# A change to a kernel

A Trainium2 kernel in raw Bass. Each change is traced through the code before it is run; then its result is given, and at the end why.

## The inputs

From the reference program:

~~~python
D_MODEL = 1024
BATCH = 1
SEQ = 1024
DEPTH = 4
DEC_BATCH = 1
DEC_SEQ = 32
PAST_LEN = 512
CHUNK = 64
N_MIXERS = 3
Q_BLOCK = 128
EPS = 1e-6
NEG = -1e30
MIX_W = D_MODEL
MEM_TOKENS = 256
MEM_HEADS = 4
MEM_HEAD_DIM = 64
MEM_W = MEM_HEADS * MEM_HEAD_DIM
BRANCH_W = MIX_W - MEM_W
GATE_W = MIX_W
A_HEADS = 12
A_HEAD_DIM = 64
A_BAND_CHUNKS = 8
A_PAST_ROWS = A_BAND_CHUNKS * CHUNK
A_REL_CLIP = 128
B_HEADS = 6
B_HEAD_DIM = 64
B_V_DIM = 2 * B_HEAD_DIM
C_HEADS = 12
C_NOPE = 64
C_ROPE = 32
C_V = 64
C_Q_LORA = 384
C_KV_LORA = 256
ROPE_BASE = 10000.0
N_A = (DEPTH + 2) // 3
N_B = (DEPTH + 1) // 3
N_C = DEPTH // 3
IN_A = 3 * A_HEADS * A_HEAD_DIM + MEM_W + GATE_W
IN_B = 2 * B_HEADS * 2 * B_HEAD_DIM + B_HEADS * B_V_DIM + MEM_W + GATE_W
IN_C = C_Q_LORA + C_KV_LORA + C_ROPE + MEM_W + GATE_W
kernel_name = "hybrid_chunk_stream_encoder_step"
~~~

The reference program's inputs, by name, type and shape:

~~~text
x_prompt: float32 [1, 1024, 1024]
x_sample: float32 [1, 32, 1024]
cache_a_k: float32 [2, 1, 512, 12, 64]
cache_a_v: float32 [2, 1, 512, 12, 64]
cache_b_k: float32 [1, 1, 512, 6, 2, 64]
cache_b_v: float32 [1, 1, 512, 6, 128]
cache_c_lat: float32 [1, 1, 512, 256]
cache_c_rope: float32 [1, 1, 512, 32]
cache_mem_k: float32 [4, 1, 256, 4, 64]
cache_mem_v: float32 [4, 1, 256, 4, 64]
mem_prompt: float32 [1, 256, 1024]
norm_g: float32 [4, 1024]
final_g: float32 [1024]
mem_norm_g: float32 [4, 1024]
w_mem_kv: float32 [4, 1024, 512]
w_out: float32 [4, 1024, 1024]
w_in_a: float32 [2, 1024, 3584]
rel_bias_a: float32 [2, 257, 12]
w_in_b: float32 [1, 1024, 3584]
lambda_b: float32 [1, 4, 64]
subln_g_b: float32 [1, 128]
w_in_c: float32 [1, 1024, 1952]
q_norm_g_c: float32 [1, 384]
kv_norm_g_c: float32 [1, 256]
w_uq_c: float32 [1, 384, 1152]
w_ukv_c: float32 [1, 256, 1536]
~~~

## The kernel

This version passes the check below. Parts that the changes do not touch are left out, as marked.

~~~python
import math
from contextlib import ExitStack
import numpy as np
import concourse.bass as bass
from concourse import mybir
F32 = mybir.dt.float32
F32R = mybir.dt.float32r
ALU = mybir.AluOpType
ACT = mybir.ActivationFunctionType
D = 1024
KT = D // 128
SEQ, DEC, PAST = 1024, 32, 512
TOK = SEQ + DEC
KEYS = TOK + PAST
MEMT = 256
CHUNK_TOK = TOK // 3
CHUNK_KEY = KEYS // 4
DEPTH, CHUNK = 4, 64
BAND = 640
EPS = 1e-6
NEG = -1e30
Q_LORA, KV_LORA, ROPE = 384, 256, 32
SCALE_64 = 64.0 ** -0.5
SCALE_C = 96.0 ** -0.5
KINDS = "ABCA"
LAM_INIT = 0.8 - 0.6 * math.exp(-0.3 * 1)
PASSES = ((0, 0), (0, 1), (1, 0))
PV_PASSES = ((0, 0), (1, 0), (0, 1))
G_NORM, G_FINAL, G_MEM, G_SUB, G_Q, G_KV = 0, 32, 40, 72, 73, 76
N_GAINS = 78
PROB = 4928
class Tile:
    def __init__(self, q0, rows, segs, bias0):
        self.q0, self.rows, self.segs, self.bias0 = q0, rows, segs, bias0
        self.width = segs[-1][1] + segs[-1][2]
class Chunk:
    def __init__(self, cells, rects, mults):
        self.cells, self.rects, self.mults = cells, rects, mults
class Unit:
    def __init__(self, job, g, tiles, chunks, q0, qn):
        self.job, self.g, self.tiles, self.chunks = job, g, tiles, chunks
        self.q0, self.qn = q0, qn
        self.size = 2 * sum(t.width for t in tiles)
        self.decoded = g == 4
class Job:
    def __init__(self, n, kind, layer, index, tile):
        self.n, self.kind, self.layer, self.index, self.tile = n, kind, layer, index, tile
        self.v_turned, self.sides = [], {}
        self.units = units_of(self)
class Side:
    def __init__(self, n, weight, k_tiles, what, a, cols, dst, job, chunk, chunks, bank):
        self.n, self.weight, self.k_tiles, self.what = n, weight, k_tiles, what
        self.a, self.cols, self.dst, self.job = a, cols, dst, job
        self.chunk, self.chunks, self.bank = chunk, chunks, bank
        self.before = None
def key_segments(first, count):
    return [(first + a, a, min(512, count - a)) for a in range(0, count, 512)]
def token_chunks(total, size):
    return [(a, min(size, total - a)) for a in range(0, total, size)]
# ... lines 60 to 73 left out
    both = [b for b in range(spans[0][0], spans[1][1]) if all(x <= b < y for x, y in spans)]
    alone = [[b for b in range(x, y) if b not in both] for x, y in spans]
    column = lambda b, t: 128 * (b - spans[t][0])
    chunks = []
    if kind == "B":
        listed = [(b, (0, 1)) for b in both] + [(b, (t,)) for t in range(2) for b in alone[t]]
# ... lines 80 to 100 left out
    for cells, mults in chunks:
        rects = []
        for at in sorted(x[5] for x in cells):
# ... lines 104 to 110 left out
    kind = job.kind
# ... lines 112 to 117 left out
    cells, mults = [], []
    for i, (b, n) in enumerate(keys):
        for lane in range(lanes):
# ... lines 121 to 126 left out
    tiles = [Tile(SEQ, DEC, segs, 384 if kind == "B" else 0)]
    return Unit(job, 4, tiles, [Chunk(cells, rects, mults)], SEQ, DEC)
def units_of(job):
    out = []
    for g in (0, 1, 2, 3) if job.kind == "M" else (1, 2, 0, 3):
        tiles, spans = prompt_tiles(job.kind, g)
        out.append(Unit(job, g, tiles, prompt_chunks(job.kind, spans), 256 * g, 256))
    return out + [decoded_unit(job)]
V_TURNS = {"M": [(0, [0, 128, 256, 384], 128)]}
V_TURNS["A"] = V_TURNS["B"] = [(0, [0, 128, 256, 384], 128), (4, [512, 640, 768, 896], 128), (12, [SEQ], DEC)]
V_TURNS["C"] = V_TURNS["A"] + [(8, [TOK, TOK + 128, TOK + 256, TOK + 384], 128)]
THIRDS, QUARTERS, KEY_QUARTERS = (token_chunks(TOK, CHUNK_TOK), token_chunks(TOK, TOK // 4),
                                  token_chunks(KEYS, CHUNK_KEY))
OPERANDS = {
# ... lines 141 to 145 left out
BESIDE = {"M": (0, 1, 1, 0, 0), "A": (2, 1, 3, 2, 1), "B": (2, 1, 3, 2, 1), "C": (3, 3, 5, 3, 1)}
AHEAD = {"M": 1, "A": 0, "B": 0, "C": 0}
OUT_ORDER = (6, 7, 0, 1, 2, 3, 4, 5)
OUT_EARLY = (6,)
# ... lines 150 to 164 left out
    def phase(self, name, **more):
        more["before"] = dict(turns=self.n_turns, scores=self.n_scores, unit=self.unit_done,
                              side=self.sides[-1] if self.sides else None)
        self.order.append(("phase", self.n_phases, name, more))
        self.n_phases += 1
    def weight(self, source, index, k_tiles, late=False):
        n = len(self.weights)
        self.weights.append((source, index, k_tiles, late))
        return n
    def used(self, *weights):
        for w in weights:
            if w + 2 < len(self.weights) and not self.weights[w + 2][3]:
                self.split(w + 2)
    def split(self, n):
        self.order.append(("wsplit", n))
        if n + 2 < len(self.weights) and not self.weights[n + 2][3]:
            self.order.append(("wload", n + 2))
    def job(self, kind, layer, index, tile):
        j = Job(len(self.jobs), kind, layer, index, tile)
        j.before = self.jobs[-1] if self.jobs else None
        j.stored_before = self.stored
        if kind in "AB":
# ... lines 187 to 202 left out
    def side(self, weight, k_tiles, what, a, cols, dst, job, chunk, chunks, bank):
        s = Side(len(self.sides), weight, k_tiles, what, a, cols, dst, job, chunk, chunks, bank)
        s.before, s.unit_before = self.bank_held[bank], self.unit_done
        self.bank_held[bank] = s
        self.sides.append(s)
        return s
    def operand_sides(self, job, bank_of):
        out = []
        for what, kt, chunks in OPERANDS[job.kind]:
            w = job.operand_weights[what]
            job.sides[what] = [self.side(w, kt, what, a, n, None, job, c, len(chunks), bank_of(len(out) + c))
                               for c, (a, n) in enumerate(chunks)]
            out += job.sides[what]
        return out
    def part(self, s, part, parts):
        self.order.append(("part", s, part, parts))
        if part == parts - 1 and s.chunk == s.chunks - 1 and s.what != "mem":
            if s.what in ("k", "v"):
                self.order.append((s.what + "store", s.job))
            self.last_side[s.weight] = s
            self.used(s.weight)
    def scores(self, u, t):
        tile = u.tiles[t]
        n = self.n_scores
        self.n_scores += 1
        banks = (0, 1) if tile.width > 512 else (t % 2,)
        found = [self.score_bank[b] for b in banks if self.score_bank[b] is not None]
        for b in banks:
            self.score_bank[b] = n
        tile.n, tile.after, tile.at = n, max(found) if found else None, 512 * banks[0]
        self.order.append(("S", u, t))
    def times_v(self, u, c):
        if c == 0:
            u.o_before = self.bank_held[0]
            self.bank_held[0] = u
        self.order.append(("pv", u, c))
    def turn(self, u, c):
        u.chunks[c].a, u.chunks[c].p = self.n_turns, self.n_pairs
        self.n_turns += 1
        self.n_pairs += 1
        self.order.append(("turn", u, c))
    def v_turn(self, job, v):
        job.v_turned.append(self.n_turns)
        self.n_turns += 1
        self.order.append(("vt", job, v))
    def memory(self, layer, t):
        self.part(self.side(None, KT, "mem", 0, MEMT, 4 * layer + t, None, t, 4, t % 2), 0, 1)
    def sum_of_squares(self, u):
        u.sum_turn = self.n_turns
        self.sum_turns[self.n_turns] = u
        self.n_turns += 1
        self.order.append(("bsum", u))
    def stream(self, jobs, late=()):
        order = self.order
        first = jobs[0]
# ... lines 258 to 268 left out
        if first.kind in "AB":
            order.append(("vconv", first))
        order += [("N", units[0], 0), ("N", units[0], 1)]
        listed = []
# ... lines 273 to 292 left out
        last = self.unit_done = units[-1]
# ... lines 294 to 300 left out
        job, n = u.job, len(u.chunks)
        at = job.units.index(u)
# ... lines 303 to 370 left out
    for layer, kind in enumerate(KINDS):
# ... lines 372 to 408 left out
    for layer, x in enumerate(layers):
        kind = x["kind"]
# ... lines 411 to 478 left out
    def __init__(self, sem):
        self.sem, self.value, self.final, self.values = sem, 0, 0, {}
    def mark(self, *key, by=1):
        self.value += by
        self.values[key] = self.value
        return self.sem
    def upto(self, *key):
        return self.sem, self.values.get(key, 0) if not self.final else self.values[key]
    def all(self):
        return self.sem, self.final
class Counting:
    def __getattr__(self, name):
        return self
    def __call__(self, *args, **more):
        return self
def encoder(nc, x_in, mem_in, w8, wc_q, wc_kv, gains_in, lambda_in, rel_in, kcache, vcache, lat_cache,
# ... lines 495 to 498 left out
    def sbuf(name, free, dtype=F32, at=None):
        size = 4 * int(np.prod(free))
        where = place[0] if at is None else at
        if at is None:
            place[0] += -(-size // 32) * 32
        return nc.alloc_sbuf_tensor_at(name, [128, *free], dtype, offset=where)
    h_at = place[0]
    h_flat = sbuf("h_split", [2 * KT * TOK], F32R)
    y_sb = sbuf("y_sb", [KT, TOK])
# ... lines 508 to 520 left out
    mem_rstd = sbuf("mem_rstd", [MEMT], F32, at=qkv_at + 32 * KT * 128 + 16 * MEMT)
    assert qkv_at + 32 * KT * 128 + 20 * MEMT <= place[0]
    raw = [sbuf("raw0", [KEYS]), sbuf("raw1", [KEYS])]
    c_cache = sbuf("c_cache", [2, PAST], at=place[0])
    mem_x = sbuf("mem_x", [KT, MEMT], F32, at=place[0])
    mem_lo = sbuf("mem_lo", [KT, MEMT], F32R, at=place[0])
    mem_hi = sbuf("mem_hi", [KT, MEMT], F32R, at=place[0] + 4 * KT * MEMT)
    prob = sbuf("prob", [PROB])
    qo_at = place[0]
    qo_sp = sbuf("q_odd_split", [2, TOK], F32R)
    q_raw = sbuf("q_raw", [TOK], at=qo_at)
    b_squares = sbuf("b_squares", [2, 256], at=qo_at + 4 * TOK)
    b_rstd = sbuf("b_rstd", [2, 256], at=qo_at + 4 * TOK + 2048)
    lam = sbuf("lam", [256], at=place[0])
    v_cache = sbuf("v_cache", [4, 128], at=place[0])
    rope_sb = sbuf("rope_sb", [TOK])
    rstd_sb = sbuf("rstd", [TOK], at=place[0])
    pt = sbuf("pt_split", [2, 2, 512], F32R)
    bias = sbuf("bias", [2 * BAND])
    ident = sbuf("ident", [128])
    ones = sbuf("ones", [128])
    gains = sbuf("gains", [N_GAINS])
    slopes = sbuf("slopes", [6])
    recip = sbuf("recip", [256])
    stat = sbuf("stat", [40])
# ... lines 546 to 552 left out
    cq_v = h_flat[:, cq_at:cq_at + 6 * TOK].rearrange("p (s k t) -> p s k t", s=2, k=3)
    ko_at = cq_at + 6 * TOK
    ko_v = h_flat[:, ko_at:ko_at + 2 * KEYS].rearrange("p (s t) -> p s t", s=2)
    qe_raw = sbuf("q_even_raw", [TOK], F32, at=h_at + 4 * (ko_at + 2 * KEYS))
    split_v = lambda x: x.rearrange("p (b l d) -> p b l d", l=2, d=64)
    v_lo = split_v(v_flat[:, 0:13 * 128])
    v_hi = v_flat[:, 13 * 128:].rearrange("p (b l d) -> p b l d", l=2, d=128)
    vb_sp = v_flat[:, 0:2 * 13 * 128].rearrange("p (s b d) -> p s b d", s=2, b=13)
    cached_v = v_cache[:, :, :].rearrange("p b (l d) -> p b l d", l=2)
    def halves_of_v(kind, rows, block, n):
        if kind == "B":
            return [split_v(v_flat[0:rows, 128 * (13 * x + block):128 * (13 * x + block + n)]) for x in range(2)]
        return v_hi[0:rows, block:block + n, :, 0:64], v_lo[0:rows, block:block + n]
    pairs = lambda x: x.rearrange("p (a b) -> p a b", a=2)
    rope_v = pairs(rope_sb[:, :])
    qo_raw = w_rest[:, 4:6, Q_LORA:Q_LORA + TOK // 2]
    ko_raw = w_rest[:, 0:4, Q_LORA:Q_LORA + CHUNK_KEY]
    rstd = rstd_sb[:, :]
    s_ps = [ctx.enter_context(nc.psum_tensor(f"scores{i}", [128, 1024], F32)) for i in range(2)]
    t_ps = [ctx.enter_context(nc.psum_tensor(f"turned{i}", [128, 512], F32)) for i in range(2)]
    acc = [ctx.enter_context(nc.psum_tensor(f"acc{i}", [128, 512], F32)) for i in range(2)]
    pair_banks = [s_ps[i // 2][:, 512 * (i % 2):512 * (i % 2) + 512] for i in range(4)] + [t[:, :] for t in t_ps]
    signals = []
    def signal(name):
        signals.append(Signal(ctx.enter_context(nc.semaphore(name))))
        return signals[-1]
    consts_loaded = signal("consts_loaded")
    ones_set, lam_dots, lam_exps, lam_set = (signal(n) for n in ("ones_set", "lam_dots", "lam_exps", "lam_set"))
    mem_loaded, rstd_stored = signal("mem_loaded"), signal("rstd_stored")
    mw_loaded = [signal(f"mw_loaded{i}") for i in range(4)]
    mw_hi_made, mw_lo_made = signal("mw_hi_made"), signal("mw_lo_made")
    mem_normed, mem_hi_made, mem_lo_made = signal("mem_normed"), signal("mem_hi_made"), signal("mem_lo_made")
    w_loaded = [signal(f"w_loaded{i}") for i in range(2)]
    whi_made, wlo_made = signal("whi_made"), signal("wlo_made")
    side_ready, side_read, side_turned = signal("side_ready"), signal("side_read"), signal("side_turned")
    pair_ready, pair_read = signal("pair_ready"), signal("pair_read")
    operand_hi, operand_lo = signal("operand_hi"), signal("operand_lo")
    vcached_hi, vcached_lo = signal("vcached_hi"), signal("vcached_lo")
    turned, turned_hi, turned_lo = signal("turned"), signal("turned_hi"), signal("turned_lo")
    pv_done, o_gated, o_read = signal("pv_done"), signal("o_gated"), signal("o_read")
    scores_ready, scores_biased = signal("scores_ready"), signal("scores_biased")
    exps_ready, recips_ready, lam_recips = signal("exps_ready"), signal("recips_ready"), signal("lam_recips")
    sums_squared = signal("sums_squared")
    probs_ready = signal("probs_ready")
    sums_logged, sum_recips = signal("sums_logged"), signal("sum_recips")
    kcache_loaded, vcache_loaded, bias_loaded = signal("kcache_loaded"), signal("vcache_loaded"), signal("bias_loaded")
    bias_made = signal("bias_made")
    k_stored, v_stored = signal("k_stored"), signal("v_stored")
    b_squared, b_summed, b_logged, b_rooted = (signal(n) for n in ("b_squared", "b_summed", "b_logged", "b_rooted"))
    b_normed = signal("b_normed")
    squared, summed, logged, rooted = signal("squared"), signal("summed"), signal("logged"), signal("rooted")
    x_squared, x_summed = [signal(f"x_squared{i}") for i in range(2)], signal("x_summed")
    out_sq_added = signal("out_sq_added")
    normed, normed_hi, normed_lo = signal("normed"), signal("normed_hi"), signal("normed_lo")
# ... lines 607 to 610 left out
    memkv_stored, rotated = signal("memkv_stored"), signal("rotated")
    latcache_loaded, rope_loaded, latcache_hi, latcache_lo = (
        signal(n) for n in ("latcache_loaded", "rope_loaded", "latcache_hi", "latcache_lo"))
    keys_roped = signal("keys_roped")
    plan = course()
    out_tile = {w: (m["layer"], f) for t in plan.order if t[0] == "phase" and t[2] == "out"
                for m in (t[3],) for f, w in enumerate(m["weights"])}
# ... lines 618 to 634 left out
    def norm_slot(n):
        return raw[n % 2][:, 0:TOK], 2
    def key_parts(job, part):
        if job.kind == "M":
            return (slice(0, 256), slice(0, 2 * MEMT)) if part == 0 else (slice(256, TOK), None)
        return (slice(0, 512), slice(0, 512)) if part == 0 else (slice(512, TOK), slice(512, KEYS))
# ... lines 641 to 654 left out
    def moving(s):
        if s.what == "mem":
            return lambda x, k: (mem_hi, mem_lo)[x][:, k, :]
        src = cq_v if s.what in ("uqe", "uqo") else lat_v if s.what in ("ck", "cv") else h_v
        return lambda x, k: src[:, x, k, s.a:s.a + s.cols]
    def stationary(s):
        if s.what == "mem":
            return mw_hi[:, s.dst % 4, :], mw_lo[:, s.dst % 4, :]
        return w_hi[:, s.weight % 2, :], w_lo[:, s.weight % 2, :]
    def stat_at(u, t):
        return 4 * (u.n % 2) + 2 * t
    def sum_square(u, t):
        at = 32 + 2 * (u.n % 4) + t
        return stat[0:u.tiles[t].rows, at:at + 1]
    def last_turn(job):
        return job.v_turned[-1]
    def sync_program(sp):
        for dst, src in ((ident[:, :], ident_in), (gains[:, :], gains_in), (slopes[:, :], slope_in),
                         (lam[:, :], lambda_in.partition_broadcast(128))):
            sp.dma_start(dst, src).then_inc(consts_loaded.mark("consts", by=16), 16)
        norm_key = None
        for item in plan.order:
# ... lines 677 to 795 left out
    def scalar_program(act):
# ... lines 797 to 860 left out
        for item in plan.order:
# ... lines 862 to 948 left out
            elif name == "turn":
# ... lines 950 to 952 left out
                if chunk.p >= 2:
                    act.wait_ge(*pv_done.upto(chunk.p - 2))
                for i, (rows, c0, n) in enumerate(chunk.rects):
                    ins = act.activation(pt[0:rows, chunk.p % 2, 0, c0:c0 + n], t_ps[chunk.a % 2][0:rows, c0:c0 + n], ACT.Copy)
                ins.then_inc(turned_hi.mark(chunk.a), 1)
            elif name == "conv":
                _, job, part = item
                if part == 0:
                    if job.kind == "M" and job.index == 0:
                        act.wait_ge(*memkv_stored.upto(job.layer))
                        act.wait_ge(*rstd_stored.upto("mem"))
                    if job.before is not None:
# ... lines 965 to 977 left out
            elif name == "vt":
# ... lines 979 to 981 left out
                if v == 0 and job.before is not None:
                    act.wait_ge(*pv_done.upto(job.before.units[-1].chunks[-1].p))
                act.wait_ge(*turned.upto(a))
                act.activation(halves_of_v(job.kind, rows, block, n)[0], split_v(t_ps[a % 2][0:rows, 0:128 * n]),
# ... lines 986 to 992 left out
            elif name == "evac" and item[1].job.kind == "C":
                u = item[1]
                act.wait_ge(*pv_done.upto(u.chunks[-1].p))
                if u.before.job.kind == "C":
                    act.wait_ge(*o_read.upto(u.before.n))
                for lane in range(2):
                    act.activation(recip[64 * lane:64 * lane + 64, 0:u.qn], acc[0][64:128, 256 * lane:256 * lane + u.qn],
                                   ACT.Ln).then_inc(sums_logged.mark(u.n), 1)
                act.wait_ge(*sums_logged.upto(u.n))
                act.activation(recip[:, 0:u.qn], recip[:, 0:u.qn], ACT.Exp, scale=-1.0).then_inc(sum_recips.mark(u.n), 1)
            elif name == "evac" and item[1].job.kind == "B":
                u = item[1]
                act.wait_ge(*pv_done.upto(u.chunks[-1].p))
                act.activation(b_squares[:, u.n % 2, 0:u.qn], acc[0][:, 0:u.qn],
                               ACT.Square).then_inc(b_squared.mark(u.n), 1)
            elif name == "bsum":
                u = item[1]
                out = b_rstd[:, u.n % 2, 0:u.qn]
                act.wait_ge(*b_summed.upto(u.n))
                act.activation(out, t_ps[u.sum_turn % 2][:, 0:u.qn], ACT.Ln, scale=1.0 / 128).then_inc(b_logged.mark(u.n), 1)
                act.wait_ge(*b_logged.upto(u.n))
                act.activation(out, out, ACT.Exp, scale=-0.5).then_inc(b_rooted.mark(u.n), 1)
            elif name == "square":
                _, layer, f = item
                act.wait_ge(*out_added.upto(layer, f, 2))
                if f == 0:
# ... lines 1019 to 1021 left out
                if f >= 2:
                    act.wait_ge(*out_sq_added.upto(layer, f - 1))
                act.activation(raw[min(f, 1)][:, 0:TOK], y_sb[:, f, :], ACT.Square).then_inc(squared.mark("out", layer, f), 1)
    def vector_program(dve):
        dve.wait_ge(*consts_loaded.upto("consts"))
# ... lines 1027 to 1033 left out
        dve.scalar_tensor_tensor(out=neg_lam, in0=small[:, 6:7], scalar=-LAM_INIT, in1=small[:, 5:6],
                                 op0=ALU.add, op1=ALU.subtract).then_inc(lam_set.mark(0), 1)
        dve.tensor_scalar(sub_gain, gains[:, G_SUB:G_SUB + 1], 1.0 - LAM_INIT, None, ALU.mult).then_inc(lam_set.mark(1), 1)
        dve.wait_ge(*lam_set.upto(1))
        norm_key = None
        last_gate = None
        def low_half_of_y(layer, k):
            dve.wait_ge(*y_hi.upto(layer, k))
            dve.tensor_tensor(h_v[:, 1, k, :], y_sb[:, k, :], h_v[:, 0, k, :].bitcast(F32),
                              ALU.subtract).then_inc(y_lo.mark(layer, k), 1)
        def rotate(key, x, dst, tmp):
            dve.tensor_tensor(tmp[64:96], x[96:128], rope_v[96:128], ALU.mult)
            dve.tensor_tensor(dst[64:96], x[64:96], rope_v[64:96], ALU.mult).then_inc(rotated.mark(*key, 1), 1)
            dve.wait_ge(*rotated.upto(*key, 1))
            dve.tensor_tensor(dst[64:96], dst[64:96], tmp[64:96], ALU.add).then_inc(rotated.mark(*key, 2), 1)
        for item in plan.order:
            name = item[0]
            if name == "phase":
                _, ph, what, more = item
                if what == "norm":
# ... lines 1054 to 1060 left out
                    for n, (tile, g, hi, _, store) in enumerate(steps):
# ... lines 1062 to 1067 left out
                        dve.scalar_tensor_tensor(out=slot, in0=tile, scalar=gains[:, g:g + 1], in1=rstd[:, 0:w],
                                                 op0=ALU.mult, op1=ALU.mult).then_inc(normed.mark(ph, n), 1)
                elif what == "latent_cache":
                    dve.wait_ge(*side_read.upto(more["before"]["side"].n))
# ... lines 1072 to 1074 left out
                elif what == "key_rope":
                    dve.wait_ge(*normed_stored[0].upto(norm_key, 0))
                    dve.wait_ge(*normed_stored[1].upto(norm_key, 1))
                    dve.wait_ge(*normed_lo.upto(norm_key, 1))
# ... lines 1079 to 1147 left out
            elif name == "bprep":
# ... lines 1149 to 1153 left out
                if job.kind == "A":
                    both = bias[:, :].rearrange("p (h k) -> p h k", h=2)
                    dve.memset(both[64:128, :, 0:CHUNK], NEG)
                    dve.memset(both[0:64, :, BAND - CHUNK:BAND], NEG).then_inc(bias_made.mark(job.n), 1)
                elif job.kind == "B":
                    dve.tensor_scalar(bias[:, 0:1024], bias[:, 0:1024], slopes[:, job.index:job.index + 1], None,
                                      ALU.mult).then_inc(bias_made.mark(job.n), 1)
            elif name == "vconv":
                job = item[1]
                dve.wait_ge(*vcache_loaded.upto(job.n))
                dve.wait_ge(*pv_done.upto(job.before.units[-1].chunks[-1].p))
                dve.tensor_copy(halves_of_v(job.kind, 128, 8, 4)[0], cached_v).then_inc(vcached_hi.mark(job.n), 1)
            elif name == "S":
# ... lines 1167 to 1183 left out
            elif name == "N" and item[1].job.kind != "C":
# ... lines 1185 to 1191 left out
                if u.job.kind != "B":
                    dve.tensor_scalar(p[0], p[0], inverse[0], None, ALU.mult)
                    dve.tensor_scalar(p[1], p[1], inverse[1], None, ALU.mult).then_inc(probs_ready.mark(tile.n), 1)
                    continue
                lam_ratio = stat[0:rows, 24 + i // 2:25 + i // 2]
                dve.tensor_scalar(lam_ratio, inverse[1], neg_lam[0:rows, :], stat[0:rows, 8 + i:9 + i],
                                  ALU.mult, ALU.mult).then_inc(lam_recips.mark(tile.n), 1)
                dve.wait_ge(*lam_recips.upto(tile.n))
                dve.scalar_tensor_tensor(out=p[0], in0=p[1], scalar=lam_ratio, in1=p[0],
                                         op0=ALU.mult, op1=ALU.add).then_inc(probs_ready.mark(tile.n), 1)
            elif name == "turn":
                _, u, c = item
                chunk = u.chunks[c]
                dve.wait_ge(*turned_hi.upto(chunk.a))
                for rows, c0, n in chunk.rects:
                    ins = dve.tensor_tensor(pt[0:rows, chunk.p % 2, 1, c0:c0 + n], t_ps[chunk.a % 2][0:rows, c0:c0 + n],
                                            pt[0:rows, chunk.p % 2, 0, c0:c0 + n].bitcast(F32), ALU.subtract)
                ins.then_inc(turned_lo.mark(chunk.a), 1)
            elif name == "vt":
                _, job, v = item
# ... lines 1212 to 1214 left out
                hi, lo = halves_of_v(job.kind, rows, block, n)
                dve.tensor_tensor(lo, split_v(t_ps[a % 2][0:rows, 0:128 * n]), hi.bitcast(F32),
                                  ALU.subtract).then_inc(turned_lo.mark(a), 1)
            elif name == "evac":
                u = item[1]
                q = slice(u.q0, u.q0 + u.qn)
                dve.wait_ge(*side_read.upto(last_gate.n))
                if u.job.kind == "B":
                    gate = y_sb[:, u.job.tile, q]
                    dve.wait_ge(*b_squared.upto(u.n))
                    dve.scalar_tensor_tensor(out=gate, in0=acc[0][:, 0:u.qn], scalar=sub_gain, in1=gate,
                                             op0=ALU.mult, op1=ALU.mult).then_inc(o_read.mark(u.n), 1)
                else:
                    if u.job.kind == "C":
                        dve.wait_ge(*sums_logged.upto(u.n))
                    else:
                        dve.wait_ge(*pv_done.upto(u.chunks[-1].p))
                    for lane in range(2):
                        gate = y_sb[64 * lane:64 * lane + 64, u.job.tile, q]
                        ins = dve.tensor_tensor(gate, acc[0][0:64, 256 * lane:256 * lane + u.qn], gate, ALU.mult)
                    ins.then_inc((o_gated if u.job.kind == "C" else o_read).mark(u.n), 1)
            elif name == "emul" and item[1].job.kind == "C":
                u = item[1]
                gate = y_sb[:, u.job.tile, u.q0:u.q0 + u.qn]
                dve.wait_ge(*o_gated.upto(u.n))
                dve.wait_ge(*sum_recips.upto(u.n))
                dve.tensor_tensor(gate, gate, recip[:, 0:u.qn], ALU.mult).then_inc(o_read.mark(u.n), 1)
            elif name == "bmul":
                u = item[1]
                gate = y_sb[:, u.job.tile, u.q0:u.q0 + u.qn]
                dve.wait_ge(*o_read.upto(u.n))
                dve.wait_ge(*b_rooted.upto(u.n))
                dve.tensor_tensor(gate, gate, b_rstd[:, u.n % 2, 0:u.qn], ALU.mult).then_inc(b_normed.mark(u.n), 1)
    def pool_program(pool):
        norm_key = None
        pool.memset(ones[:, :], 1.0)
        pool.memset(eps_sb, EPS).then_inc(ones_set.mark(0), 1)
        for item in plan.order:
            name = item[0]
            if name == "wsplit":
                n = item[1]
                wide = 128 * plan.weights[n][2]
                pool.wait_ge(*whi_made.upto(n))
                pool.tensor_tensor(w_lo[:, n % 2, 0:wide], w_raw[:, n % 2, 0:wide],
                                   w_hi[:, n % 2, 0:wide].bitcast(F32), ALU.subtract).then_inc(wlo_made.mark(n), 1)
            elif name == "phase":
                _, ph, what, more = item
                if what == "norm":
                    norm_key = ph
                    for n, (_, _, hi, lo, _) in enumerate(norm_plan(more["what"], more.get("layer", 0))[3]):
                        if hi is not None:
                            pool.wait_ge(*normed_hi.upto(ph, n))
                            pool.tensor_tensor(lo, norm_slot(n)[0], hi.bitcast(F32),
                                               ALU.subtract).then_inc(normed_lo.mark(ph, n), 1)
                elif what == "operands" and more["kind"] == "C":
                    pool.wait_ge(*normed_hi.upto(norm_key, KT - 1))
                    pool.wait_ge(*memkv_stored.upto(more["layer"]))
                    pool.memset(v_hi[:, :, :, 64:128].bitcast(F32), 1.0).then_inc(ones_set.mark("values"), 1)
                elif what == "latent_cache":
                    pool.wait_ge(*latcache_hi.upto(0))
                    pool.tensor_tensor(lat_v[:, 1, :, TOK:KEYS], c_cache[:, :, :], lat_v[:, 0, :, TOK:KEYS].bitcast(F32),
                                       ALU.subtract).then_inc(latcache_lo.mark(0), 1)
            elif name == "msplit":
                _, layer, t = item
                pool.wait_ge(*mw_hi_made.upto(layer, t))
                pool.tensor_tensor(mw_lo[:, t, :], mw_raw[:, t, :], mw_hi[:, t, :].bitcast(F32),
                                   ALU.subtract).then_inc(mw_lo_made.mark(layer, t), 1)
            elif name == "mnorm" and item[1] > 0:
                _, layer, k = item
                pool.wait_ge(*mem_hi_made.upto(layer, k))
                pool.tensor_tensor(mem_lo[:, k, :], mem_x[:, k, :], mem_hi[:, k, :].bitcast(F32),
                                   ALU.subtract).then_inc(mem_lo_made.mark(layer, k), 1)
            elif name == "conv":
                _, job, part = item
                for i, (x, hi, lo) in enumerate(splits_of(job, part)):
                    pool.wait_ge(*operand_hi.upto(job.n, part, i))
                    pool.tensor_tensor(lo, x, hi.bitcast(F32), ALU.subtract).then_inc(operand_lo.mark(job.n, part), 1)
            elif name == "vconv":
                job = item[1]
                pool.wait_ge(*vcached_hi.upto(job.n))
                hi, lo = halves_of_v(job.kind, 128, 8, 4)
                pool.tensor_tensor(lo, cached_v, hi.bitcast(F32), ALU.subtract).then_inc(vcached_lo.mark(job.n), 1)
            elif name == "square":
                _, layer, f = item
                if 1 <= f <= 6:
                    pool.wait_ge(*squared.upto("out", layer, f))
                    pool.tensor_tensor(raw[0][:, 0:TOK], raw[0][:, 0:TOK], raw[1][:, 0:TOK],
                                       ALU.add).then_inc(out_sq_added.mark(layer, f), 1)
    def tensor_program(pe):
        pe.wait_ge(*consts_loaded.upto("consts"))
        pe.wait_ge(*ones_set.upto(0))
        norms = {}
        def held_free(held):
            if isinstance(held, Side):
                pe.wait_ge(*(side_turned if held.what in ("uqe", "uqo") else side_read).upto(held.n))
            elif held is not None:
                pe.wait_ge(*(o_gated if held.job.kind == "C" else o_read).upto(held.n))
        def turn_free(a):
            if a in plan.sum_turns:
                pe.wait_ge(*b_logged.upto(plan.sum_turns[a].n))
            elif a >= 0:
                pe.wait_ge(*turned_lo.upto(a))
        def sums(chunks, squares, first, last):
            for c, (a, n) in enumerate(chunks):
                ins = pe.matmul(pair_banks[c][:, 0:n], ones[:, :], squares[:, a:a + n], start=first, stop=last)
            return ins
        def pair(weights, x, ks, hi_ready, lo_ready, key, made):
            for w in weights:
                pe.wait_ge(*whi_made.upto(w))
            passes = ((0, 0), (1, 0), (0, 1))
            for k in ks:
# ... lines 1326 to 1330 left out
                for y, i in listed:
# ... lines 1332 to 1336 left out
                    for c, (a, n) in enumerate(THIRDS):
                        ins = pe.matmul(pair_banks[3 * i + c][:, 0:n], (w_hi, w_lo)[ws][:, w % 2, 128 * k:128 * k + 128],
                                        x[:, xs, k, a:a + n], start=k == ks[0] and y == 0, stop=k == ks[-1] and y == 2)
                        if k == ks[-1] and y == 2:
                            ins.then_inc(made(i, c), 1)
        for item in plan.order:
            name = item[0]
# ... lines 1344 to 1348 left out
                    tiles, _, chunks, _ = norm_plan(more["what"], more.get("layer", 0))
# ... lines 1350 to 1400 left out
            elif name == "part":
# ... lines 1402 to 1421 left out
                if part == parts - 1:
                    ins.then_inc(side_ready.mark(s.n), 1)
            elif name == "S":
                _, u, t = item
# ... lines 1426 to 1433 left out
                for key, col, n in tile.segs:
                    for y, (qs, ks) in enumerate(PASSES):
                        for lane in range(2):
# ... lines 1437 to 1440 left out
                            ins = pe.matmul(s_ps[lane][0:tile.rows, tile.at + col:tile.at + col + n],
                                            q[rows, qs, tile.q0:tile.q0 + tile.rows], k[rows, ks, key:key + n],
                                            start=y == 0, stop=y == 2)
                ins.then_inc(scores_ready.mark(tile.n), 1)
            elif name == "turn":
                _, u, c = item
# ... lines 1447 to 1452 left out
                for lane, t, _, n, column, to in chunk.cells:
                    rows, at = u.tiles[t].rows, u.at[t][lane] + column
                    ins = pe.transpose(t_ps[chunk.a % 2][0:n, to:to + rows], prob[0:rows, at:at + n], ident[0:rows, 0:rows])
                ins.then_inc(turned.mark(chunk.a), 1)
            elif name == "vt":
                _, job, v = item
# ... lines 1459 to 1465 left out
                for i, col in enumerate(columns):
                    ins = pe.transpose(t_ps[a % 2][0:rows, 128 * i:128 * i + 128], raw[0][:, col:col + rows], ident[:, :])
                ins.then_inc(turned.mark(a), 1)
            elif name == "pv":
                _, u, c = item
                job, chunk = u.job, u.chunks[c]
                at, last = job.units.index(u), c == len(u.chunks) - 1
                pe.wait_ge(*turned_hi.upto(chunk.a))
                if c == 0:
                    held_free(u.o_before)
                    if at < len(job.v_turned):
                        pe.wait_ge(*turned_lo.upto(job.v_turned[at]))
                    if at == 4:
                        pe.wait_ge(*turned_lo.upto(job.v_turned[-1]))
                        if job.kind in "AB":
                            pe.wait_ge(*vcached_lo.upto(job.n))
                    if job.kind == "C" and job.index == 0:
                        pe.wait_ge(*ones_set.upto("values"))
                for y, (vs, ps) in enumerate(PV_PASSES):
                    if y == 2:
                        pe.wait_ge(*turned_lo.upto(chunk.a))
                    for i, (lane, block, n, src, dst, w) in enumerate(chunk.mults):
                        if job.kind == "B":
                            rows, values = 128, vb_sp[0:n, vs, block, :]
                        elif vs == 0 and job.kind == "C":
                            rows, values = 128, v_hi[0:n, block, lane, :]
                        elif vs == 0:
                            rows, values = 64, v_hi[0:n, block, lane, 0:64]
                        else:
                            rows, values = 64, v_lo[0:n, block, lane, :]
                        ins = pe.matmul(acc[0][0:rows, dst:dst + w], values,
                                        pt[0:n, chunk.p % 2, ps, src:src + w],
                                        start=c == 0 and i == 0 and y == 0,
                                        stop=last and i == len(chunk.mults) - 1 and y == 2)
                ins.then_inc(pv_done.mark(chunk.p), 1)
            elif name == "bsum":
                u = item[1]
                turn_free(u.sum_turn - 2)
                pe.wait_ge(*b_squared.upto(u.n))
                pe.wait_ge(*sums_squared.upto(u.tiles[-1].n))
                out = t_ps[u.sum_turn % 2]
                pe.matmul(out[:, 0:u.qn], ones[:, :], b_squares[:, u.n % 2, 0:u.qn], start=True, stop=False)
                for t, tile in enumerate(u.tiles):
                    ins = pe.matmul(out[:, 128 * t:128 * t + tile.rows], sum_square(u, t).to_broadcast([tile.rows, 128]),
                                    ident[0:tile.rows, 0:tile.rows], start=False, stop=t == len(u.tiles) - 1)
                ins.then_inc(b_summed.mark(u.n), 1)
    counting = Counting()
    for program in (sync_program, scalar_program, vector_program, pool_program, tensor_program):
        program(counting)
    for s in signals:
        s.final, s.value = s.value, 0
    block = ctx.enter_context(nc.Block())
# ... lines 1518 to 1523 left out
def _feature_tiles(x):
    t, f = x.shape
    return x.T.reshape(f // 128, 128, t).transpose(1, 0, 2)
def _weight_tile(w, columns):
    k = w.shape[0] // 128
    return w[:, columns].reshape(k, 128, 128).transpose(1, 0, 2).reshape(128, k * 128)
# ... lines 1530 to 1546 left out
def kernel(**inputs):
# ... lines 1548 to 1555 left out
    for layer in range(DEPTH):
        w8 += [_weight_tile(a["w_mem_kv"][layer], cols(128 * t)) for t in range(4)]
    swapped = np.r_[ROPE // 2:ROPE, 0:ROPE // 2]
    for layer, kind in enumerate(KINDS):
        w = w_in[layer]
        n_mix = w.shape[1] - 256 - D
        gate = lambda first, last: [_weight_tile(w, cols(n_mix + 256 + 128 * t)) for t in range(first, last)]
# ... lines 1563 to 1601 left out
    for name in list(arrays):
        arrays[name] = np.ascontiguousarray(arrays[name])
        aps[name] = nc.dram_tensor(name, arrays[name].shape, F32, kind="ExternalInput").ap()
    for name, shape in outs.items():
        aps[name] = nc.dram_tensor(name, shape, F32, kind="ExternalOutput").ap()
    aps["x_scr"] = [nc.dram_tensor(f"x_scr{i}", (128, KT, TOK), F32, kind="Internal").ap() for i in range(DEPTH - 1)]
    aps["rstd_scr"] = nc.dram_tensor("rstd_scr", (128, MEMT), F32, kind="Internal").ap()
# ... lines 1609 to 1625 left out
~~~

## The check

Each version is built for the chip and then run in the instruction-level simulator with its race detector on. The run must end, and the outputs must be finite and agree with the reference within bounds. A version can fail by a data race, a semaphore race, a deadlock, NaN or inf, wrong values, a read of memory that it has not written, or a refusal by the build. The simulator fills memory that was never written with NaN and refuses most reads of bytes that still belong to an earlier tile.

## Change 1, to the kernel above

~~~diff
--- before.py
+++ after.py
@@ -530,6 +530,7 @@
     qo_sp = sbuf("q_odd_split", [2, TOK], F32R)
     q_raw = sbuf("q_raw", [TOK], at=qo_at)
     b_squares = sbuf("b_squares", [2, 256], at=qo_at + 4 * TOK)
+    o_sum = sbuf("o_sum", [2, 512], at=qo_at + 4 * TOK)
     b_rstd = sbuf("b_rstd", [2, 256], at=qo_at + 4 * TOK + 2048)
     lam = sbuf("lam", [256], at=place[0])
     v_cache = sbuf("v_cache", [4, 128], at=place[0])
@@ -562,6 +563,8 @@
     def halves_of_v(kind, rows, block, n):
         if kind == "B":
             return [split_v(v_flat[0:rows, 128 * (13 * x + block):128 * (13 * x + block + n)]) for x in range(2)]
+        if kind in "AM":
+            return v_hi[0:rows, block:block + n, :, 0:64], v_hi[0:rows, block:block + n, :, 64:128]
         return v_hi[0:rows, block:block + n, :, 0:64], v_lo[0:rows, block:block + n]
     pairs = lambda x: x.rearrange("p (a b) -> p a b", a=2)
     rope_v = pairs(rope_sb[:, :])
@@ -589,7 +592,7 @@
     operand_hi, operand_lo = signal("operand_hi"), signal("operand_lo")
     vcached_hi, vcached_lo = signal("vcached_hi"), signal("vcached_lo")
     turned, turned_hi, turned_lo = signal("turned"), signal("turned_hi"), signal("turned_lo")
-    pv_done, o_gated, o_read = signal("pv_done"), signal("o_gated"), signal("o_read")
+    pv_done, o_half, o_gated, o_read = signal("pv_done"), signal("o_half"), signal("o_gated"), signal("o_read")
     scores_ready, scores_biased = signal("scores_ready"), signal("scores_biased")
     exps_ready, recips_ready, lam_recips = signal("exps_ready"), signal("recips_ready"), signal("lam_recips")
     sums_squared = signal("sums_squared")
@@ -1003,6 +1006,8 @@
             elif name == "evac" and item[1].job.kind == "B":
                 u = item[1]
                 act.wait_ge(*pv_done.upto(u.chunks[-1].p))
+                if u.before.job.kind == "M":
+                    act.wait_ge(*o_read.upto(u.before.n))
                 act.activation(b_squares[:, u.n % 2, 0:u.qn], acc[0][:, 0:u.qn],
                                ACT.Square).then_inc(b_squared.mark(u.n), 1)
             elif name == "bsum":
@@ -1224,15 +1229,28 @@
                     dve.wait_ge(*b_squared.upto(u.n))
                     dve.scalar_tensor_tensor(out=gate, in0=acc[0][:, 0:u.qn], scalar=sub_gain, in1=gate,
                                              op0=ALU.mult, op1=ALU.mult).then_inc(o_read.mark(u.n), 1)
-                else:
-                    if u.job.kind == "C":
-                        dve.wait_ge(*sums_logged.upto(u.n))
-                    else:
-                        dve.wait_ge(*pv_done.upto(u.chunks[-1].p))
+                elif u.job.kind == "C":
+                    dve.wait_ge(*sums_logged.upto(u.n))
                     for lane in range(2):
                         gate = y_sb[64 * lane:64 * lane + 64, u.job.tile, q]
                         ins = dve.tensor_tensor(gate, acc[0][0:64, 256 * lane:256 * lane + u.qn], gate, ALU.mult)
-                    ins.then_inc((o_gated if u.job.kind == "C" else o_read).mark(u.n), 1)
+                    ins.then_inc(o_gated.mark(u.n), 1)
+                else:
+                    both = lambda x: x.rearrange("p (l q) -> p l q", l=2)[:, :, 0:u.qn]
+                    dve.wait_ge(*pv_done.upto(u.chunks[-1].p))
+                    if u.before is not None and u.before.before is not None:
+                        dve.wait_ge(*o_read.upto(u.before.before.n))
+                    dve.tensor_copy(both(o_sum[0:64, u.n % 2, :]), both(acc[0][64:128, :])).then_inc(o_half.mark(u.n), 1)
+                    dve.wait_ge(*o_half.upto(u.n))
+                    dve.tensor_tensor(both(o_sum[0:64, u.n % 2, :]), both(acc[0][0:64, :]), both(o_sum[0:64, u.n % 2, :]),
+                                      ALU.add).then_inc(o_gated.mark(u.n), 1)
+            elif name == "emul" and item[1].job.kind in "AM":
+                u = item[1]
+                dve.wait_ge(*o_gated.upto(u.n))
+                for lane in range(2):
+                    gate = y_sb[64 * lane:64 * lane + 64, u.job.tile, u.q0:u.q0 + u.qn]
+                    ins = dve.tensor_tensor(gate, o_sum[0:64, u.n % 2, 256 * lane:256 * lane + u.qn], gate, ALU.mult)
+                ins.then_inc(o_read.mark(u.n), 1)
             elif name == "emul" and item[1].job.kind == "C":
                 u = item[1]
                 gate = y_sb[:, u.job.tile, u.q0:u.q0 + u.qn]
@@ -1266,9 +1284,8 @@
                             pool.wait_ge(*normed_hi.upto(ph, n))
                             pool.tensor_tensor(lo, norm_slot(n)[0], hi.bitcast(F32),
                                                ALU.subtract).then_inc(normed_lo.mark(ph, n), 1)
-                elif what == "operands" and more["kind"] == "C":
-                    pool.wait_ge(*normed_hi.upto(norm_key, KT - 1))
-                    pool.wait_ge(*memkv_stored.upto(more["layer"]))
+                elif what == "latents":
+                    pool.wait_ge(*pv_done.upto(more["before"]["unit"].chunks[-1].p))
                     pool.memset(v_hi[:, :, :, 64:128].bitcast(F32), 1.0).then_inc(ones_set.mark("values"), 1)
                 elif what == "latent_cache":
                     pool.wait_ge(*latcache_hi.upto(0))
@@ -1308,7 +1325,7 @@
             if isinstance(held, Side):
                 pe.wait_ge(*(side_turned if held.what in ("uqe", "uqo") else side_read).upto(held.n))
             elif held is not None:
-                pe.wait_ge(*(o_gated if held.job.kind == "C" else o_read).upto(held.n))
+                pe.wait_ge(*(o_read if held.job.kind == "B" else o_gated).upto(held.n))
         def turn_free(a):
             if a in plan.sum_turns:
                 pe.wait_ge(*b_logged.upto(plan.sum_turns[a].n))
@@ -1481,22 +1498,32 @@
                             pe.wait_ge(*vcached_lo.upto(job.n))
                     if job.kind == "C" and job.index == 0:
                         pe.wait_ge(*ones_set.upto("values"))
-                for y, (vs, ps) in enumerate(PV_PASSES):
-                    if y == 2:
+                final = len(chunk.mults) - 1
+                if job.kind in "AM":
+                    listed = [(0, i) for i in range(final + 1)] + [(2, i) for i in range(final + 1)]
+                    if last:
+                        listed = listed[:final] + listed[final + 1:] + [(0, final)]
+                else:
+                    listed = [(y, i) for y in range(3) for i in range(final + 1)]
+                lo_awaited = False
+                for y, i in listed:
+                    vs, ps = PV_PASSES[y]
+                    lane, block, n, src, dst, w = chunk.mults[i]
+                    if ps == 1 and not lo_awaited:
                         pe.wait_ge(*turned_lo.upto(chunk.a))
-                    for i, (lane, block, n, src, dst, w) in enumerate(chunk.mults):
-                        if job.kind == "B":
-                            rows, values = 128, vb_sp[0:n, vs, block, :]
-                        elif vs == 0 and job.kind == "C":
-                            rows, values = 128, v_hi[0:n, block, lane, :]
-                        elif vs == 0:
-                            rows, values = 64, v_hi[0:n, block, lane, 0:64]
-                        else:
-                            rows, values = 64, v_lo[0:n, block, lane, :]
-                        ins = pe.matmul(acc[0][0:rows, dst:dst + w], values,
-                                        pt[0:n, chunk.p % 2, ps, src:src + w],
-                                        start=c == 0 and i == 0 and y == 0,
-                                        stop=last and i == len(chunk.mults) - 1 and y == 2)
+                        lo_awaited = True
+                    if job.kind == "B":
+                        rows, values = 128, vb_sp[0:n, vs, block, :]
+                    elif vs == 0 and (job.kind == "C" or ps == 0):
+                        rows, values = 128, v_hi[0:n, block, lane, :]
+                    elif vs == 0:
+                        rows, values = 64, v_hi[0:n, block, lane, 0:64]
+                    else:
+                        rows, values = 64, v_lo[0:n, block, lane, :]
+                    ins = pe.matmul(acc[0][0:rows, dst:dst + w], values,
+                                    pt[0:n, chunk.p % 2, ps, src:src + w],
+                                    start=c == 0 and i == 0 and y == 0,
+                                    stop=last and (y, i) == listed[-1])
                 ins.then_inc(pv_done.mark(chunk.p), 1)
             elif name == "bsum":
                 u = item[1]
~~~

### Trace

1. The hunks, in order.
- New `o_sum`, [2, 512] F32, at `qo_at + 4 * TOK`, on top of `b_squares` and `b_rstd`.
- `halves_of_v` for kinds A and M: the low half of V goes to `v_hi[..., 64:128]`, not `v_lo`.
- New semaphore `o_half`.
- ScalarE B `evac` waits for `o_read` of a preceding M unit.
- VectorE A/M `evac` copies `acc[0][64:128]` into `o_sum[0:64]` and adds `acc[0][0:64]`. A new `emul` branch multiplies `y_sb` by `o_sum` and marks `o_read`.
- The GpSimd memset of ones into `v_hi[..., 64:128]` moves to phase "latents", behind `pv_done`.
- `held_free` waits `o_gated` for A, M and C, and `o_read` for B.
- `pv` for A/M runs passes 0 and 2 only. Pass 0 writes 128 rows, and on the last chunk `(0, final)` is issued last.

2. Space. `qo_sp` is 2 × 1056 × 4 = 8448 bytes. `o_sum` starts at byte 4224 and is 4096 bytes, so it ends at 8320, inside `qo_sp`. `place[0]` does not move. Slot 0 (4224 to 6272) is `b_squares` and slot 1 (6272 to 8320) is `b_rstd`.
Does `o_sum` destroy live `qo_sp` data? Bytes 4224 onward are `qo_sp[:, 1, :]`. Which kinds use `qo_sp`, and when it is written, lies in `splits_of` and the `S` branch, which are left out. This stays open.

3. Arithmetic of the A/M `pv`, for a chunk with two mults (`final` = 1).
- Not last: `listed` = (0,0), (0,1), (2,0), (2,1).
- Last: (0,0), (2,0), (2,1), (0,1).
- Pass 0 has vs = 0, ps = 0. `v_hi[0:n, block, lane, :]` has 128 columns, so rows 0:64 receive hi·p_hi and rows 64:128 receive lo·p_hi.
- Pass 2 has ps = 1 and 64 rows, and adds hi·p_lo to rows 0:64.

The two halves together hold the three terms of the old `PV_PASSES`. `turned_lo` is awaited before the first ps = 1 matmul, as before.

4. PSUM bits. `start` is set on (c = 0, y = 0, i = 0), now a 128-row matmul. The Trainium skill, "PSUM — Partial Sum Buffer", states that this flag clears the written-bits of the whole bank on the quadrants written, and that later matmuls overwrite where a bit is clear. All four quadrants are cleared, so lane 1's first matmul at its own columns overwrites.
With `final` = 0 on a unit of one chunk, `listed` would be (2,0), (0,0), with `start` on the second matmul. A decoded unit has one chunk, but its cells loop over keys and lanes. `decoded_unit` is partly left out, and more than one mult is what its loops suggest.

5. Readers of `acc[0]`. The copy waits `pv_done.upto(u.chunks[-1].p)`. The add waits `o_half`, which orders the same-engine read of `o_sum`. `o_gated` is marked on the add, the last reader of the bank, and `held_free` now waits for it on A and M. The next writer of the bank is therefore held. ScalarE does not read the A/M `pv` result in `acc[0]`, so with these waits no two engines meet in the bank over it.
The columns read are 0:qn and 256:256+qn, the same columns the old gate multiply read, now on rows 64:128 as well. Every mult has a 128-row pass, so those rows are written.

6. Is the copy legal? The input is PSUM partitions 64:128 and the output is SBUF 0:64, one input with a shifted output. The C branch does a like shift on ScalarE, and the old gate multiply for lane 1 read PSUM 0:64 and wrote SBUF 64:128 on VectorE. The add has one PSUM input and one SBUF input, both starting at partition 0. One PSUM tensor input is within the limit.

7. The new `emul` multiply:
`dve.tensor_tensor(gate, o_sum[0:64, u.n % 2, 256 * lane:256 * lane + u.qn], gate, ALU.mult)`, with `gate = y_sb[64 * lane:64 * lane + 64, ...]`.
- Lane 0: in0 is SBUF from partition 0, in1 is SBUF from partition 0. They agree.
- Lane 1: in0 is `o_sum` from partition 0, in1 is `y_sb` from partition 64. Both are SBUF tensors, starting in quadrants 0 and 2.

Was the old line of this form? There in0 was `acc[0][0:64, ...]`, in PSUM, so only one input was in SBUF. The printed two-input lines of the passing code keep their SBUF inputs aligned: `rotate` pairs `x[96:128]` with `rope_v[96:128]`, and the C `emul` uses all 128 partitions on both sides.
The Trainium skill, "VectorE: DVE Perf Modes", states that the compiler back end compares the start partitions of the SBUF inputs of `tensor_tensor` and refuses the instruction with NCC_IBIR297 when they differ. It adds that such an instruction can hang the chip together with a later unheld one. Here 0 differs from 64, and the check builds for the chip.

8. Is the branch emitted? Whether the plan lists `emul` for A/M units is decided in `stream` and `unit`, which are left out. Both cases can be followed from printed lines.
- Listed: every A or M unit emits the lane 1 instruction of step 7, the first in layer 0.
- Not listed: `o_read` is never marked for A/M. `upto` returns `self.values[key]` once `final` is nonzero, which B and C marks make it. An `o_read.upto` of an A or M unit then raises a KeyError while the programs are written.

The existing test `name == "emul" and item[1].job.kind == "C"` points to the first case. In both, no run is reached.

9. Remaining places.
- Slot reuse: unit n writes slot n % 2 after `o_read` of unit n − 2. For n = 0 and 1 the wait is skipped, for n = 2 it waits unit 0's `emul`. This needs `emul` of n − 2 to come earlier on VectorE, an order that is left out.
- B after M: `b_squares` waits `o_read` of the last M unit. That count also covers the unit before it.
- The moved memset loses its waits on `normed_hi` and `memkv_stored` and gains `pv_done` of the prior unit, the last reader of the low V columns. Phase "latents" is not printed, and `ones_set.upto("values")` depends on it.
- `vt` and `vconv` write the low halves behind the `pv_done` wait held by their high-half writers, through `vcached_hi` in `vconv`.

10. Weighing. The lane 1 multiply in the A/M `emul` has SBUF inputs at partitions 0 and 64. This holds on every schedule and is met at build time, before any simulation. The aliasing of `o_sum` with `qo_sp` and the relaxed memset waits are only possible races, and would show later. The forecast is a refusal by the build.

Verdict before the run: the build refuses it (chance of passing: 7 in 100).

### Result

The version passed the check. It also gave the right result on a Trainium2 chip.

## Why change 1 passed

A near version was refused by the build:

~~~text
AssertionError: tensor_tensor: in0 and in1 cannot both be in PSUM; an instruction reads at most one non-scalar input from PSUM (copy one to SBUF first)
  line 1634, in kernel: encoder(nc, **aps)
  line 1545, in encoder: block.vector(vector_program)
  line 1243, in vector_program: dve.tensor_tensor(both(o_sum[0:64, u.n % 2, :]), both(acc[0][0:64, :]), both(acc[0][64:128, :]),
~~~

From that version to this one:

~~~diff
--- before.py
+++ after.py
@@ -593,5 +593,5 @@
     vcached_hi, vcached_lo = signal("vcached_hi"), signal("vcached_lo")
     turned, turned_hi, turned_lo = signal("turned"), signal("turned_hi"), signal("turned_lo")
-    pv_done, o_gated, o_read = signal("pv_done"), signal("o_gated"), signal("o_read")
+    pv_done, o_half, o_gated, o_read = signal("pv_done"), signal("o_half"), signal("o_gated"), signal("o_read")
     scores_ready, scores_biased = signal("scores_ready"), signal("scores_biased")
     exps_ready, recips_ready, lam_recips = signal("exps_ready"), signal("recips_ready"), signal("lam_recips")
@@ -1241,5 +1241,7 @@
                     if u.before is not None and u.before.before is not None:
                         dve.wait_ge(*o_read.upto(u.before.before.n))
-                    dve.tensor_tensor(both(o_sum[0:64, u.n % 2, :]), both(acc[0][0:64, :]), both(acc[0][64:128, :]),
+                    dve.tensor_copy(both(o_sum[0:64, u.n % 2, :]), both(acc[0][64:128, :])).then_inc(o_half.mark(u.n), 1)
+                    dve.wait_ge(*o_half.upto(u.n))
+                    dve.tensor_tensor(both(o_sum[0:64, u.n % 2, :]), both(acc[0][0:64, :]), both(o_sum[0:64, u.n % 2, :]),
                                       ALU.add).then_inc(o_gated.mark(u.n), 1)
             elif name == "emul" and item[1].job.kind in "AM":
~~~

The easiest place to break is the sum of the two halves of `acc[0]`: rows 0:64 hold hi·p_hi + hi·p_lo, rows 64:128 hold lo·p_hi. The near version added them directly, with `both(acc[0][0:64, :])` and `both(acc[0][64:128, :])` as inputs, and the build refused: "in0 and in1 cannot both be in PSUM". The rule comes from the message. The Trainium skill, "PSUM — Partial Sum Buffer", adds that the chip reads a second PSUM input as zeros.

This version copies rows 64:128 into `o_sum[0:64, ...]` first, so the add has one PSUM input. `dve.wait_ge(*o_half.upto(u.n))` orders the add behind the copy. `o_gated` sits on the add, the last reader of the bank, and `held_free` waits for it.

The lane 1 multiply in `emul` has SBUF inputs at partitions 0 and 64. The page cited in step 7 says the back end refuses that form. This build accepted it and the chip result was right, so run and page disagree; no message says why. The hang on that page needs a later unheld instruction whose read through the second SBUF interface shares a quadrant with this one's in1, partitions 64:128. The multiply writes from partition 64, so a successor writing SBUF from partition 0 is held. That is likely the protection; the order is not printed, and other orders are not run.

The trace in hindsight. Step 7 went wrong, and step 10 made it certain: "Here 0 differs from 64, and the check builds for the chip." The partitions were read correctly. The step assumed without checking that this build applies the NCC_IBIR297 comparison. No printed line shows that either way. Step 8 carried the error on: "In both, no run is reached" is false for the case in which `emul` is listed, since the run was reached and passed. The cited page also gives a hang model for such instructions on trn2, which suggests that they can reach a chip; the refusal deserved to be weighed as possible, and the held rule traced for the next VectorE instruction.

Steps 2, 3 and 5 recount correctly, and step 6 named the one-PSUM-input limit. Step 4 skipped the last chunk, where (2, final) precedes (0, final): once the `start` matmul has been issued before them, each adds where the bit is set and overwrites where it is clear, so the sum holds. The possible races of step 10, `o_sum` over `qo_sp` and the moved memset, were not reported by the detector; their deciding lines are left out.

To carry over. When a change sums two partition ranges of one PSUM bank on VectorE, check that at most one tensor input is in PSUM and that a wait orders the staging copy before the add. Two SBUF inputs with different start partitions were not refused by this raw Bass build, so weigh that refusal as uncertain and trace the hang condition on the following VectorE instruction.
